# A change to a kernel

A Trainium2 kernel in raw Bass. Each change is traced through the code before it is run; then its result is given, and at the end why.

## The inputs

From the reference program:

~~~python
D_MODEL = 1024
BATCH = 1
SEQ = 256
DEPTH = 2
HY_WIDTH = 768
HY_EMB = 33
HY_FFN = 64
HY_FAST_DECAY_PCT = 0.3
HY_SLOW_DECAY_PCT = 1.5
HY_TARGET = 1e-2
HEAD_DIM = 64
ATT_GROUPS = ((128, 1), (512, 4), (2048, 16))
HEADS_PER_GROUP = 4
N_HEADS = HEADS_PER_GROUP * len(ATT_GROUPS)
ATT_WIDTH = N_HEADS * HEAD_DIM
ATT_OUT = HEADS_PER_GROUP * HEAD_DIM
ROPE_THETA = 10000.0
N_BRANCHES = 2
IN_SPLITS = (3 * HY_WIDTH, ATT_WIDTH, ATT_WIDTH, ATT_WIDTH, D_MODEL, D_MODEL)
IN_COLS = sum(IN_SPLITS)
N_EXPERTS = 16
N_GROUPS = 4
EXPERTS_PER_GROUP = N_EXPERTS // N_GROUPS
TOP_K = 2
D_EXPERT = 512
NORM_EPS = 1e-6
MASK_VALUE = -1e30
kernel_name = "hybrid_hyena_dilated_attn_grouped_moe_encoder"
_drawn_inputs = setup_inputs
def setup_inputs(seed: int = 0) -> dict:
    key = jax.random.key(seed)
    ks = iter(jax.random.split(key, 32))
    def nrm(shape, scale):
        return jax.random.normal(next(ks), shape, jnp.float32) * scale
    D, E, F = D_MODEL, N_EXPERTS, D_EXPERT
    C3 = 3 * HY_WIDTH
    return {
        "x": nrm((BATCH, SEQ, D), 1.0),
        "c": nrm((BATCH, D), 1.0),
        "norm1_g": 1.0 + nrm((DEPTH, D), 0.02),
        "norm2_g": 1.0 + nrm((DEPTH, D), 0.02),
        "w_ada": nrm((DEPTH, D, 6 * D), D ** -0.5),
        "b_ada": nrm((DEPTH, 6 * D), 0.02),
        "w_in": nrm((DEPTH, D, IN_COLS), D ** -0.5),
        "w_sc": nrm((DEPTH, 3, C3), 3 ** -0.5),
        "b_sc": nrm((DEPTH, C3), 0.02),
        "hf_w1": nrm((DEPTH, HY_EMB, HY_FFN), HY_EMB ** -0.5),
        "hf_b1": nrm((DEPTH, HY_FFN), 0.1),
        "hf_w2": nrm((DEPTH, HY_FFN, HY_FFN), HY_FFN ** -0.5),
        "hf_b2": nrm((DEPTH, HY_FFN), 0.1),
        "hf_w3": nrm((DEPTH, HY_FFN, HY_FFN), HY_FFN ** -0.5),
        "hf_b3": nrm((DEPTH, HY_FFN), 0.1),
        "hf_w4": nrm((DEPTH, HY_FFN, 2 * HY_WIDTH), 0.01),
        "hf_freq": 1.0 + nrm((DEPTH, HY_FFN), 0.01),
        "hy_bias": nrm((DEPTH, HY_WIDTH), 0.5),
        "w_br_h": nrm((DEPTH, HY_WIDTH, D), HY_WIDTH ** -0.5),
        "w_br_a": nrm((DEPTH, ATT_OUT, D), ATT_OUT ** -0.5),
        "w_out": nrm((DEPTH, D, D), D ** -0.5),
        "router_w": nrm((D, E), D ** -0.5),
        "router_bias": nrm((E,), 0.01),
        "moe_w1": nrm((DEPTH, E, D, F), D ** -0.5),
        "moe_w3": nrm((DEPTH, E, D, F), D ** -0.5),
        "moe_w2": nrm((DEPTH, E, F, D), F ** -0.5),
        "final_g": 1.0 + nrm((D,), 0.02),
    }
def setup_inputs(seed=0):
    import zlib
    import numpy as np
    out = dict(_drawn_inputs(seed))
    spreads = {}
    factors = {'hf_freq': 8.0, 'final_g': 2.796}
    for name, (base, spread) in spreads.items():
        noise = np.random.default_rng([zlib.crc32(name.encode()), seed]).standard_normal(out[name].shape)
        drawn = base * np.exp(spread * noise) if base else spread * noise
        out[name] = __import__('jax').numpy.asarray(drawn.astype(out[name].dtype))
    for name, factor in factors.items():
        out[name] = (out[name] * factor).astype(out[name].dtype)
    return out
~~~

## The kernel

This version passes the check below. Parts that the changes do not touch are left out, as marked.

~~~python
from collections import deque
from contextlib import ExitStack
import numpy as np
import concourse.bass as bass
from concourse import mybir
F32 = mybir.dt.float32
I32 = mybir.dt.int32
ALU = mybir.AluOpType
ACT = mybir.ActivationFunctionType
AX = mybir.AxisListType
P = 128
D = 1024
SEQ = 256
DEPTH = 2
NT = SEQ // P
ND = D // P
HY = 768
NH_CH = HY // P
# ... lines 19 to 21 left out
HD = 64
HALF = HD // 2
GROUPS = 3
HPG = 4
# ... lines 26 to 30 left out
CLASS = SEQ // CLASSES
KEYS = SEQ + 2 * CLASS
UNITS = NT * HPG
NE = 16
# ... lines 35 to 38 left out
NF = FE // P
# ... lines 40 to 51 left out
W = 512
HW2 = HY // 2
TAPS = SEQ + 1
FOLD = P + 1
SCALE = HD ** -0.5
N_ADA = 6 * D // W
IN_A = 9
N_EARLY = 4
N_LATE = 10
# ... lines 61 to 66 stand in the diff
C_ID = 0
C_ONE = C_ID + P
C_T = C_ONE + P
# ... lines 70 to 108 left out
    at, back, g = np.arange(P) + 0.5, np.arange(FOLD), np.arange(P)
# ... lines 110 to 167 left out
def trunk_kernel(nc, t, out):
    with ExitStack() as ctx:
        def sb(name, shape, dt=F32):
            return ctx.enter_context(nc.sbuf_tensor(name, shape, dt))
        def sem(name):
            return ctx.enter_context(nc.semaphore(name))
# ... lines 174 to 177 left out
        hT = sb("hT", [P, ND, SEQ])
        g2b = sb("g2b", [P, D])
        LATE = 2 * 8 * W
        wide = sb("wide", [P, LATE + 2 * SEQ + 2 * HW2 + TAPS + ND * 32 + (DEPTH + 2) * FFN])
        late = deque((SEQ * 2, HW2, 3 * P, TAPS, ND * 32, DEPTH * FFN, FFN, FFN))
        at = [LATE]
# ... lines 184 to 187 left out
        hy = wide[:, 0:2 * 8 * W - D]
# ... lines 189 to 198 left out
        x0T = hy[:, 5 * HY:5 * HY + NH_CH * SEQ].rearrange("p (c n) -> p c n", c=NH_CH)
# ... lines 200 to 208 left out
        router = sb("router", [P, ND, NE])
# ... lines 210 to 215 left out
        n2 = sb("n2", [P, DEPTH, ND])
        hvT = sb("hvT", [DEPTH * FFN, 4])
        modT = sb("modT", [P, 6 * ND])
        A1 = sb("A1", [P, ND])
        A2 = sb("A2", [P, ND])
# ... lines 221 to 226 left out
        hrow = stat[0:4, 4:8, :].rearrange("k a b -> k (a b)")
        shifted = stat[:, 4:8, :].rearrange("p a b -> p (a b)").rearrange("p (k e) -> p k e", k=ND)
        shift_sum, shift_logit = stat[:, 8, 0:NE], stat[:, 9, 0:NE]
        crow = stat[0:ND, 8:12, :].rearrange("k a b -> k (a b)")
# ... lines 231 to 233 left out
        AREA = 6656
        area = sb("area", [P, AREA])
# ... lines 236 to 264 left out
        ztok = xn[:, :, :].rearrange("p t d -> p (t d)")[:, 0:NT * HY].rearrange("p (t c) -> p t c", t=NT)
        sg = xn[:, :, :].rearrange("p t d -> p (t d)").rearrange("p (b t n) -> p b t n", b=2, t=NT)
        cut[0] = 0
# ... lines 268 to 273 stand in the diff
        selg = [region(NT * P).rearrange("p (t s) -> p t s", t=NT) for _ in range(2)]
# ... lines 275 to 281 left out
        rt = [region(NT * NE) for _ in range(13)]
        rb = [r.rearrange("p (t e) -> p t e", t=NT) for r in rt]
        g4 = [r.rearrange("p (t g e) -> p t g e", t=NT, g=NG) for r in rt]
        score, biased, tA, tB, oh1, oh2, oh, gate_, pos_, ahead, top, logit, tC = range(13)
# ... lines 286 to 300 left out
        routerA = turned_in[:, 0:ND * 32].rearrange("p (k e) -> p k e", k=ND)
        part = turned_in[:, ND * 32:].rearrange("p (t s) -> p t s", t=NT)
# ... lines 303 to 317 left out
        bank = [ctx.enter_context(nc.psum_tensor(f"bank{i}", [P, 512], F32)) for i in range(8)]
        ident = cst[:, C_ID:C_ID + P]
# ... lines 320 to 327 left out
        ones = cst[:, C_ONE:C_ONE + P]
# ... lines 329 to 354 left out
        s_out = sem("s_out")
# ... lines 356 to 372 stand in the diff
        p_kt = sem("p_kt")
# ... lines 374 to 387 left out
        p_v = sem("p_v")
# ... lines 389 to 393 left out
        p_pt = sem("p_pt")
# ... lines 395 to 402 left out
        v_y = sem("v_y")
# ... lines 404 to 427 stand in the diff
        v_order = sem("v_order")
# ... lines 429 to 467 left out
        for L in range(DEPTH):
# ... lines 469 to 472 left out
        def place_blocks():
            landings = [0] * len(halves)
            free = [(u, None) for u in range(EXTRA)]
            for key in loads:
# ... lines 477 to 484 stand in the diff
                        free.append((TAIL, None))
                    u, old = free.pop(0)
# ... lines 487 to 490 left out
                else:
                    at = {u: i for i, (u, _) in enumerate(free)}
# ... lines 493 to 495 left out
                    free = [f for f in free if f[0] // 2 != r]
# ... lines 497 to 501 left out
        def slot(L, kind, b, half=None):
            space, u, value, _ = plan[L, kind, b, half]
            return space, slot_in[u], value
        def released(L, kind, b, half):
# ... lines 506 to 509 left out
            if kind == "in":
                if b < 4:
# ... lines 512 to 522 stand in the diff
            if half == 0:
# ... lines 524 to 554 left out
        def _(sp):
            sp.dma_start(zpos[0:EMB, :], t["zpos"]).then_inc(s_mlp, 16)
            sp.dma_start(hw1[:, :, :], t["hf_w1"].rearrange("l k n -> k l n")).then_inc(s_mlp, 16)
            for n, name in ((0, "hf_b1"), (3, "hf_freq")):
                sp.dma_start(hrow[n:n + 1, :], t[name].rearrange("(a l) n -> a (l n)", a=1)).then_inc(s_mlp, 16)
            for n in range(2):
                sp.dma_start(rates[32 * n:32 * n + 1, :], t["decay"][n:n + 1, :]).then_inc(s_rates, 16)
            for L, kind, b, half in loads:
                _, u, _, olds = plan[L, kind, b, half]
                dst, landing, _ = slot(L, kind, b, half)
                for old in olds:
                    if old:
# ... lines 567 to 581 stand in the diff
                elif kind == "brh":
                    sp.dma_start(dst[:, 0:NH_CH * W].rearrange("p (k f) -> p k f", f=W),
                                 t["w_br_h"][L, :, b * W:(b + 1) * W].rearrange("(k p) f -> p k f", p=P))\
                      .then_inc(landing, 16)
                elif kind == "moe":
                    s, m, e = b
                    if (m, e, half) == (0, 0, 0) and s >= len(FIXED):
                        if s == len(FIXED):
                            sp.wait_ge(v_order, L + 1)
# ... lines 591 to 610 left out
        def _(pool):
# ... lines 612 to 625 left out
            for L in range(DEPTH):
# ... lines 627 to 637 left out
                for n, g in ((2, g1b), (5, g2b)):
                    pool.dma_start(g[:, :], t["b_ada"][L, n * D:(n + 1) * D].rearrange("(a n) -> a n", a=1)
                                   .to_broadcast([P, D])).then_inc(s_gbias, 16)
                pool.wait_ge(v_sh, 2 * L + 1)
                settle(pool)
                for j in range(4):
                    half = slice(64 * (j % 2), 64 * (j % 2) + 64)
# ... lines 645 to 651 stand in the diff
                            src = t["hf_w4"][1, :, b * HY + n * HW2:b * HY + (n + 1) * HW2]
                            if (b, n) == (1, 1):
                                src = src.rearrange("k (a f) -> k a f", f=P)
                            pool.dma_start(hw4(1, b, n), src).then_inc(s_taps, 16)
            pool.wait_ge(p_up, DEPTH * STEPS * 2)
            settle(pool)
            pool.dma_start(fing, t["final_g"].rearrange("(a n) -> a n", a=1).to_broadcast([P, D])).then_inc(s_fing, 16)
            pool.wait_ge(s_out, 64)
        @block.tensor
        def _(pe):
            def mm(dst, lhsT, rhs, start, stop):
                return pe.matmul(dst, lhsT, rhs, start=start, stop=stop, skip_group_check=True)
# ... lines 664 to 669 left out
            for L in range(DEPTH):
# ... lines 671 to 674 left out
                def block_of(kind, b):
                    return landed(kind, b)[:, :].rearrange("p (k f) -> p k f", f=W)
                def ada_post(n, l=L):
                    pe.wait_ge(v_ada, l * N_ADA + n + 1)
                    part = acc(l, n)
                    if n // 2 in (2, 5):
                        q = (n // 2 == 5) * 2 + n % 2
                        if q >= 1:
                            pe.wait_ge(v_mod, l * 4 + q)
                        elif l == 0:
                            pe.wait_ge(a_ks, 8)
                        mm(bank[7 if n < N_LATE else 1][:, :], ones, part, True, True).then_inc(p_mod, 1)
                    elif n // 2 in (3, 4):
                        j = 32 * (n - 6)
                        mm(bank[6][j:j + 32, :], ones[:, 0:32], part, True, True).then_inc(p_mod, 1)
                    else:
                        for j in range(4):
                            last = mm(bank[0 if l else 6][:, n * 4 + j:n * 4 + j + 1], part[:, j * P:(j + 1) * P],
                                      ones[:, 0:1], True, True)
                        last.then_inc(p_mod, 1)
# ... lines 695 to 719 left out
                def taps(u, l):
# ... lines 721 to 727 left out
                    first = (0, FOLD)[lt] if b == 0 else (1, P)[lt]
                    dst = filter_bank(l, n)[:, 0:HW2]
                    if (l, b, n) == (1, 1, 1):
                        dst = dst.rearrange("p (a f) -> p a f", f=P)
# ... lines 732 to 741 left out
# ... lines 742 to 753 stand in the diff
# ... lines 754 to 770 left out
# ... lines 771 to 777 stand in the diff
                    ada_post(0)
                    ada_post(1)
# ... lines 780 to 914 left out
                def values(u):
                    tt, hh = u // HPG, u % HPG
                    pe.wait_ge(a_pt, L * UNITS + u + 1)
                    rows, cols = slice(hh % 2 * HD, hh % 2 * HD + HD), slice(hh * HD, (hh + 1) * HD)
# ... lines 919 to 925 left out
# ... lines 926 to 932 stand in the diff
                    if half:
                        last.then_inc(p_gate, 1)
# ... lines 935 to 942 left out
                for u in range(UNITS):
# ... lines 944 to 946 left out
                    if u in (2, 4):
                        ada_post(N_LATE + (u - 2) // 2)
# ... lines 949 to 979 stand in the diff
                        pe.wait_ge(v_br, L * 8 + 6 + k // 2)
# ... lines 981 to 1023 left out
# ... lines 1024 to 1033 stand in the diff
                mm(bank[6][:, 0:NE], ones, rb[oh][:, 1, :], False, True).then_inc(p_pos, 1)
# ... lines 1035 to 1110 left out
                def next_filter(s, spot):
# ... lines 1112 to 1117 left out
                        taps(u, L + 1)
# ... lines 1119 to 1125 stand in the diff
                        pe.wait_ge(a_selT, L * STEPS + s)
# ... lines 1127 to 1187 left out
        def _(sc):
            sc.dma_start(cst[:, 0:C_CT], t["cst"][:, 0:C_CT]).then_inc(s_id, 16)
            for n, name in ((1, "hf_b2"), (2, "hf_b3")):
                sc.dma_start(hrow[n:n + 1, :], t[name].rearrange("(a l) n -> a (l n)", a=1)).then_inc(s_mlp, 16)
            sc.dma_start(crow, t["c"][0, :].rearrange("(k p) -> k p", p=P)).then_inc(s_c, 16)
# ... lines 1193 to 1199 stand in the diff
                def squares():
# ... lines 1201 to 1242 left out
                for tt in range(NT):
                    for half in range(2):
                        sc.wait_ge(p_zt, L * 4 + 2 * tt + half + 1)
                        sc.activation(ztok[:, tt, half * HW2:(half + 1) * HW2],
                                      bank[tt * 2 + half][:, 0:HW2], ACT.Copy).then_inc(a_zt, 1)
# ... lines 1248 to 1252 left out
                    last.then_inc(a_p, 1)
# ... lines 1254 to 1263 stand in the diff
                weigh(0)
# ... lines 1265 to 1267 left out
                for u in range(UNITS):
                    sc.wait_ge(p_pt, L * UNITS + u + 1)
                    if u:
                        sc.wait_ge(p_o, L * UNITS + u)
                    sc.activation(pT, bank[5][:, 0:KEYS], ACT.Copy).then_inc(a_pt, 1)
                    if u % 2:
                        open_gate(u // 4, u // 2 % 2)
                sc.wait_ge(p_o, (L + 1) * UNITS)
                for c in range(2):
                    last = sc.activation(yatT[:, c, :].rearrange("p (j r) -> p r j", r=CLASSES),
# ... lines 1278 to 1286 stand in the diff
                      .then_inc(a_mt, 1)
# ... lines 1288 to 1298 left out
                def keep_part(tt):
                    sc.wait_ge(p_part, L * NT + tt + 1)
                    sc.activation(part[:, tt, :], bank[tt][:, 0:P], ACT.Copy).then_inc(a_part, 1)
# ... lines 1302 to 1308 left out
                square_part(1, 1).then_inc(a_chain, 1)
# ... lines 1310 to 1322 stand in the diff
                                             bias=modT[:, 3 * ND + k:3 * ND + k + 1], scale=A2[:, k:k + 1])
# ... lines 1324 to 1400 left out
        def _(dv):
# ... lines 1402 to 1411 left out
            def link(ins):
                count[0] += 1
                ins.then_inc(v_chain, 1)
                dv.wait_ge(v_chain, count[0])
            for L in range(DEPTH):
# ... lines 1417 to 1422 left out
                def ada_part(n, k, l=L, kind="ada"):
                    w, landing, value = slot(L, kind, n)
                    part, c = acc(l, n), cpad[:, k, 0:1]
                    wk = w[:, k * W:(k + 1) * W]
                    if k == 0:
                        dv.wait_ge(landing, value)
                        if n >= 2 or kind == "next":
                            dv.wait_ge(p_mod, l * N_ADA + n - 1)
                        link(dv.tensor_scalar(part, wk, c, None, ALU.mult))
                    elif k < ND - 1:
                        link(dv.scalar_tensor_tensor(part, wk, c, part, ALU.mult, ALU.add))
                    else:
                        dv.scalar_tensor_tensor(part, wk, c, part, ALU.mult, ALU.add).then_inc(v_ada, 1)
# ... lines 1436 to 1474 left out
                def shift_and_scale(l):
                    dv.wait_ge(p_mod, l * N_ADA + N_EARLY)
                    cols = slice(0, 2 * ND)
                    link(dv.tensor_tensor(modT[:, cols], bank[0 if l else 6][:, cols], bT[:, l, cols], ALU.add))
                    dv.scalar_tensor_tensor(A1[:, :], modT[:, ND:2 * ND], 1.0, vTs[l][:, R_N1:R_N1 + ND],
                                            ALU.add, ALU.mult).then_inc(v_A1, 1)
                    dv.wait_ge(v_A1, l + 1)
# ... lines 1482 to 1494 left out
                def nyquist_row(l):
                    dv.wait_ge(a_ks, (l + 1) * 8)
                    link(dv.tensor_copy(KX[:, :], Kr[:, 0, :]))
                    dv.tensor_copy(KX[0:1, :], Ks[0:1, 0, :]).then_inc(v_kx, 1)
# ... lines 1499 to 1505 stand in the diff
                    dv.wait_ge(a_c, 1)
# ... lines 1507 to 1514 left out
                    decayed(1, 0)
# ... lines 1516 to 1522 stand in the diff
                                   bank[6][:, DEPTH * P:DEPTH * P + DEPTH * 6 * ND]).then_inc(v_vec, 1)
# ... lines 1524 to 1531 left out
                for c in range(NSC):
                    dv.wait_ge(a_u, L * NSC + c + 1)
                    dst = x0T[:, c, :] if c < NH_CH else zvT[:, c - NH_CH, :] if c < 2 * NH_CH else tmp[:, 0:SEQ]
                    src = bank[c % 4]
# ... lines 1536 to 1564 left out
                def second_shift_and_scale():
                    dv.wait_ge(s_gbias, L * 96 + 96)
# ... lines 1567 to 1575 stand in the diff
                def rope(g):
                    dv.wait_ge(p_qk, L * 6 + g + 1)
                    dst = (qr if g < GROUPS else kr)[:, g % GROUPS, :, :]
                    src = bank[4 + g % 2]
# ... lines 1580 to 1657 left out
                for tt in range(NT):
# ... lines 1659 to 1695 stand in the diff
                    link(dv.tensor_tensor(mtmp, bank[2 * n + tt][:, :], g1b[:, cols], ALU.mult))
                    dv.tensor_tensor(x[:, tt, cols], x[:, tt, cols], mtmp, ALU.add).then_inc(v_wo, 1)
# ... lines 1698 to 1713 left out
                link(dv.reciprocal(rs[:, :], rs[:, :]))
# ... lines 1715 to 1730 stand in the diff
                                      b3.unsqueeze(3).to_broadcast(groups4), ALU.is_gt))
                link(dv.tensor_tensor(better[1], better[0], upper.unsqueeze(1).to_broadcast(groups4), ALU.mult))
# ... lines 1733 to 1740 left out
                link(dv.tensor_tensor(ahead_g[1], ahead_g[0], upper.unsqueeze(1).to_broadcast(among), ALU.mult))
                link(dv.tensor_tensor(ahead_g[2], ahead_g[1], ahead_g[1].rearrange("p t g h -> p t h g"), ALU.subtract))
# ... lines 1743 to 1750 stand in the diff
                link(dv.reciprocal(mx, mx))
                link(dv.tensor_tensor(rb[gate_], rb[gate_], mx.unsqueeze(2).to_broadcast([P, NT, NE]), ALU.mult))
# ... lines 1753 to 1938 left out
~~~

## The check

Each version is built for the chip and then run in the instruction-level simulator with its race detector on. The run must end, and the outputs must be finite and agree with the reference within bounds. A version can fail by a data race, a semaphore race, a deadlock, NaN or inf, wrong values, a read of memory that it has not written, or a refusal by the build. The simulator fills memory that was never written with NaN and refuses most reads of bytes that still belong to an earlier tile.

## Change 1, to the kernel above

~~~diff
--- before.py
+++ after.py
@@ -61,6 +61,8 @@
 FILTER_C = 5
 TAPS_STEP, SPECTRA_STEP = 3, 5
 RING = 6
+SEVEN = 4
+HW = W // 2
 EXTRA = 2 * RING
 TABLE, TAIL, ROWS = EXTRA + 4, EXTRA + 5, EXTRA + 6
 LAST = {(0, EXTRA): 3, (0, EXTRA + 1): 3, (0, EXTRA + 2): 1, (0, EXTRA + 3): 1, (1, EXTRA + 2): 3, (1, EXTRA + 3): 3}
@@ -268,6 +270,18 @@
         merged = region(NT * D).rearrange("p (t d) -> p t d", t=NT)
         mT = xn[:, :, :].rearrange("p t d -> p (t d)").rearrange("p (k n) -> p k n", k=ND)
         mtmp = region(W)
+        keep1, keep5 = [area[:, AREA - 4 * W + b * HW:AREA - 4 * W + (b + 1) * HW] for b in range(2)]
+        both16, both15 = mtmp[:, 0:HW], mtmp[:, HW:W]
+        def chunks(a, n):
+            return a.rearrange("p (k n) -> p k n", n=n)
+        half_h, half_d = NH_CH // 2, ND // 2
+        sums_x = [chunks(hy[:, at:at + half_h * P], P)
+                  for at in (4 * HY, 4 * HY + half_h * P, 5 * HY + NH_CH * SEQ, 5 * HY + NH_CH * SEQ + half_h * P)]
+        sums_h = [chunks(hy[:, 12 * W:13 * W], P), chunks(hy[:, 13 * W:14 * W], P),
+                  chunks(area[:, AREA - W:AREA], P), chunks(hy[:, 10 * W:11 * W], P)]
+        mixed_h = [chunks(hy[:, b * HY:(b + 1) * HY], HW) for b in range(3)]
+        mixed_d = [chunks(area[:, mtmp_end:mtmp_end + 2 * W], HW) for mtmp_end in (2 * D + W, 2 * D + 3 * W)]\
+            + [chunks(hy[:, 8 * W:10 * W], HW)]
         cut[0] = 0
         hg = hT[:, :, 0:P]
         sel = region(NT * P).rearrange("p (t s) -> p t s", t=NT)
@@ -356,17 +370,14 @@
         s_fing = sem("s_fing")
         v_chain = sem("v_chain")
         a_chain = sem("a_chain")
-        p_c = sem("p_c")
+        p_rows = sem("p_rows")
         v_c = sem("v_c")
         a_c = sem("a_c")
-        p_vec = sem("p_vec")
-        p_hv = sem("p_hv")
         v_vec = sem("v_vec")
         v_ada = sem("v_ada")
         p_mod = sem("p_mod")
         v_mod = sem("v_mod")
         v_A1 = sem("v_A1")
-        v_A2 = sem("v_A2")
         p_fil = sem("p_fil")
         v_fu = sem("v_fu")
         a_fh = sem("a_fh")
@@ -404,24 +415,26 @@
         p_gate = sem("p_gate")
         a_gate = sem("a_gate")
         p_br = sem("p_br")
+        p_sev = sem("p_sev")
+        a_sev = sem("a_sev")
+        v_sev = sem("v_sev")
+        v_sum = sem("v_sum")
+        v_mix = sem("v_mix")
         v_br = sem("v_br")
         p_mt = sem("p_mt")
         a_mt = sem("a_mt")
         p_wo = sem("p_wo")
         v_wo = sem("v_wo")
         v_sh = sem("v_sh")
-        p_sh = sem("p_sh")
+        p_shift_lg = sem("p_shift_lg")
         v_ra = sem("v_ra")
         v_sse = sem("v_sse")
         v_xT = sem("v_xT")
         a_xT = sem("a_xT")
         p_part = sem("p_part")
         a_part = sem("a_part")
-        v_lg = sem("v_lg")
-        a_xn = sem("a_xn")
-        p_lg = sem("p_lg")
-        a_lg = sem("a_lg")
-        v_oh = sem("v_oh")
+        v_lg_oh = sem("v_lg_oh")
+        a_score_xn = sem("a_score_xn")
         p_pos = sem("p_pos")
         v_layer = sem("v_layer")
         v_fin = sem("v_fin")
@@ -477,8 +490,9 @@
                 L, kind, b, half = key
                 if kind == "moe":
                     if (b, half) == ((0, 0, 0), 0):
-                        free = [(u, None) for u in (TABLE, EXTRA, EXTRA + 1, EXTRA + 2)]\
-                            + [f for f in free if f[0] < EXTRA] + [(EXTRA + 3, None)]
+                        ringed = [f for f in free if f[0] < EXTRA]
+                        free = [(u, None) for u in (TABLE, EXTRA, EXTRA + 1)]\
+                            + ringed[:RING] + [(EXTRA + 2, None)] + ringed[RING:] + [(EXTRA + 3, None)]
                         if L + 1 == DEPTH:
                             free.insert(12, (ROWS, None))
                     if (b, half) == ((0, 1, 0), 0):
@@ -512,11 +526,14 @@
                     return p_u, L * NSC + 4 * b + 4
                 if b < 7:
                     return p_qk, L * 6 + 2 * b - 7
-                return (p_v, L * 3 + (1, 3)[b - 7]) if b < IN_A else (p_gate, L * 8 + 2 * (b - IN_A) + 2)
+                if b < IN_A:
+                    return p_v, L * 3 + (1, 3)[b - 7]
+                q = b - IN_A
+                return (p_gate, L * 4 + 2 * q + 2) if q < 2 else (p_sev, (L * SEVEN + q) * 7 + 6)
             if kind == "brh":
-                return p_br, L * 8 + 2 * b + 2
+                return p_sev, (L * SEVEN + b) * 7 + 6
             if kind == "bra":
-                return p_br, L * 8 + 8
+                return p_br, L * 4 + 4
             if kind == "out":
                 return p_wo, L * 4 + 2 * b + 2
             s, m, _ = b
@@ -567,15 +584,17 @@
                         done, value = released(*old)
                         sp.wait_ge(done, value)
                     elif u == TABLE:
-                        sp.wait_ge(p_br, L * 8 + 1)
+                        sp.wait_ge(p_sev, L * SEVEN * 7 + 1)
                     elif u == ROWS:
-                        sp.wait_ge(p_br, L * 8 + 8)
+                        sp.wait_ge(p_br, L * 4 + 4)
                     elif u == TAIL:
                         sp.wait_ge(v_sel, L * STEPS + 2)
                     elif u == EXTRA + 3:
                         sp.wait_ge(v_wo, (L + 1) * 4)
+                    elif u == EXTRA + 2:
+                        sp.wait_ge(p_sev, (L + 1) * SEVEN * 7)
                     elif u >= EXTRA:
-                        sp.wait_ge(p_br, L * 8 + 4)
+                        sp.wait_ge(p_sev, (L * SEVEN + 2) * 7)
                 if kind == "bra":
                     sp.dma_start(dst[:, 0:2 * D].rearrange("p (k f) -> p k f", f=D),
                                  t["w_br_a"][L, :, :].rearrange("(k p) f -> p k f", p=P)).then_inc(landing, 16)
@@ -645,7 +664,7 @@
                     pool.dma_start(modT[half, (3 + j // 2) * ND:(4 + j // 2) * ND],
                                    mod_rows[32 * j:32 * j + 1, :].rearrange("a (p k) -> a p k", k=ND)).then_inc(s_gbias, 16)
                 if L + 1 < DEPTH:
-                    pool.wait_ge(p_lg, L + 1)
+                    pool.wait_ge(p_shift_lg, 2 * L + 2)
                     settle(pool)
                     for b in range(2):
                         for n in range(2):
@@ -742,12 +761,12 @@
                 if L == 0:
                     pe.wait_ge(s_id, 16)
                     pe.wait_ge(s_mlp, 16 * N_MLP)
-                    pe.transpose(bank[4][:, 0:4], hrow, ident[0:4, 0:4]).then_inc(p_hv, 1)
+                    pe.transpose(bank[4][:, 0:4], hrow, ident[0:4, 0:4]).then_inc(p_rows, 1)
                     mm(bank[7][:, 0:TAPS], hw1[:, :, :].rearrange("k l n -> k (l n)"), zpos[0:EMB, :], True, True)\
                         .then_inc(p_fil, 1)
                     keep_clock(3, 3)
                     pe.wait_ge(s_c, 16)
-                    pe.transpose(bank[0][:, 0:ND], crow, ident[0:ND, 0:ND]).then_inc(p_c, 1)
+                    pe.transpose(bank[0][:, 0:ND], crow, ident[0:ND, 0:ND]).then_inc(p_rows, 1)
                     pe.wait_ge(s_mlp23, 16 * 2)
                     for s, w in ((1, hw2), (2, hw3)):
                         pe.wait_ge(a_fh, s)
@@ -771,7 +790,7 @@
                     for l in range(DEPTH):
                         pe.transpose(bank[6][:, l * P:l * P + R_ALL], vrows[l][:, :], ident[0:R_ALL, 0:R_ALL])
                     pe.transpose(bank[6][:, DEPTH * P:DEPTH * P + DEPTH * 6 * ND], brow[:, :],
-                                 ident[0:DEPTH * 6 * ND, 0:DEPTH * 6 * ND]).then_inc(p_vec, 1)
+                                 ident[0:DEPTH * 6 * ND, 0:DEPTH * 6 * ND]).then_inc(p_rows, 1)
                     keep_clock(3, 4)
                     ada(2)
                     pe.wait_ge(v_vec, 4)
@@ -926,7 +945,7 @@
                 def gate(q, tt, half):
                     w = block_of("in", IN_A + q)
                     if q >= 1 and half == 0:
-                        pe.wait_ge(a_gate, L * 8 + 2 * q + tt - 1)
+                        pe.wait_ge(a_gate, L * 12 + 2 * q + tt - 1)
                     for k in range(4 * half, 4 * half + 4):
                         last = mm(bank[(7, 4)[tt]][:, :], hT[:, k, tt * P:(tt + 1) * P], w[:, k, :],
                                   k == 0, k == ND - 1)
@@ -949,31 +968,72 @@
                     if u == 5:
                         pe.wait_ge(v_sh, 2 * L + 2)
                         pe.wait_ge(v_mod, (L + 1) * 4)
-                        mm(bank[1][:, 0:NE], ones, shift_sum, True, True).then_inc(p_sh, 1)
+                        mm(bank[1][:, 0:NE], ones, shift_sum, True, True).then_inc(p_shift_lg, 1)
                 if L + 1 < DEPTH:
                     ada_post(0, L + 1)
+                def seven(i, w, src, sums, mixed, kc):
+                    n = L * SEVEN + i
+                    X, Y, V = (bank[b][:, 0:HW] for b in (2, 3, 7))
+                    def product(dst, left, right, start):
+                        for k in range(kc):
+                            last = mm(dst, left(k), right(k), start and k == 0, k == kc - 1)
+                        last.then_inc(p_sev, 1)
+                    def of(h, tt):
+                        return lambda k: src[:, h * kc + k, tt * P:(tt + 1) * P]
+                    def whole(h, c):
+                        return lambda k: w[:, h * kc + k, c * HW:(c + 1) * HW]
+                    def summed(j):
+                        return lambda k: sums[j][:, k, :]
+                    def combined(j):
+                        return lambda k: mixed[j][:, k, :]
+                    if i:
+                        pe.wait_ge(v_sev, n * 4 - 1)
+                    if i > 2:
+                        pe.wait_ge(a_gate, L * 12 + 5)
+                    product(X, of(0, 0), whole(0, 0), True)
+                    pe.wait_ge(v_sum, L * 8 + i // 2 * 4 + 1)
+                    pe.wait_ge(v_mix, n * 4 + 1)
+                    product(Y, summed(0), combined(0), True)
+                    if i:
+                        pe.wait_ge(v_sev, n * 4)
+                    else:
+                        pe.wait_ge(a_gate, L * 12 + 3)
+                    pe.wait_ge(v_sum, L * 8 + i // 2 * 4 + 2)
+                    pe.wait_ge(v_mix, n * 4 + 2)
+                    product(V, summed(1), combined(1), True)
+                    pe.wait_ge(a_sev, n * 2 + 1)
+                    product(X, of(1, 0), whole(1, 0), False)
+                    pe.wait_ge(v_sum, L * 8 + i // 2 * 4 + 3)
+                    pe.wait_ge(v_mix, n * 4 + 3)
+                    pe.wait_ge(v_sev, n * 4 + 1)
+                    product(V, summed(2), whole(0, 1), False)
+                    pe.wait_ge(v_sum, L * 8 + i // 2 * 4 + 4)
+                    pe.wait_ge(a_sev, n * 2 + 2)
+                    product(Y, summed(3), whole(1, 1), False)
+                    pe.wait_ge(v_mix, n * 4 + 4)
+                    pe.wait_ge(v_sev, n * 4 + 2)
+                    product(V, of(1, 1), combined(2), False)
                 def branch(q, w, src, ks, o):
                     for tt in range(NT):
-                        if q >= 1:
-                            pe.wait_ge(v_br, L * 8 + 2 * q + tt - 1)
+                        pe.wait_ge(v_br, L * 8 + 2 * q + tt - 1)
                         for k in range(ks):
-                            last = mm(bank[2 + tt][:, :], src[:, k, tt * P:(tt + 1) * P], w[:, k, o:o + W],
+                            last = mm(bank[(1, 4)[tt]][:, :], src[:, k, tt * P:(tt + 1) * P], w[:, k, o:o + W],
                                       k == 0, k == ks - 1)
                         last.then_inc(p_br, 1)
                 for q in range(2):
                     wv = landed("brh", q)[:, 0:NH_CH * W].rearrange("p (k f) -> p k f", f=W)
-                    branch(q, wv, x0T, NH_CH, 0)
-                    if L + 1 < DEPTH:
-                        ada_post(1 + q, L + 1)
+                    seven(q, wv, x0T, sums_x, mixed_h, half_h)
+                    if L + 1 < DEPTH and q == 0:
+                        ada_post(1, L + 1)
                 for q in (2, 3):
-                    for tt in range(NT):
-                        gate(q, tt, 0)
-                        gate(q, tt, 1)
-                        if L + 1 < DEPTH and (q, tt) == (2, 1):
-                            ada_post(3, L + 1)
+                    seven(q, block_of("in", IN_A + q), hT, sums_h, mixed_d, half_d)
+                if L + 1 < DEPTH:
+                    ada_post(2, L + 1)
                 wv = landed("bra", 0)[:, 0:2 * D].rearrange("p (k f) -> p k f", f=D)
                 pe.wait_ge(a_yat, L + 1)
                 branch(2, wv, yatT, 2, 0)
+                if L + 1 < DEPTH:
+                    ada_post(3, L + 1)
                 branch(3, wv, yatT, 2, W)
                 for k in range(ND):
                     if k % 4 == 0:
@@ -1024,10 +1084,10 @@
                 for tt in range(NT):
                     pe.wait_ge(a_part, L * NT + tt + 1)
                     last = mm(bank[2][:, tt * NE:(tt + 1) * NE], part[:, tt, :], fold, True, True)
-                last.then_inc(p_lg, 1)
+                last.then_inc(p_shift_lg, 1)
                 keep_clock(3, 9)
                 keep_clock_short(3, 3)
-                pe.wait_ge(v_oh, L + 1)
+                pe.wait_ge(v_lg_oh, 2 * L + 2)
                 mm(bank[5][:, 0:2 * NE], tri, rt[oh], True, False)
                 mm(bank[5][:, NE:2 * NE], ones, rb[oh][:, 0, :], False, True).then_inc(p_pos, 1)
                 mm(bank[6][:, 0:NE], ones, rb[oh][:, 0, :], True, False)
@@ -1119,7 +1179,7 @@
                     for u in spectra_in(L, s, spot):
                         spectrum(u, L + 1)
                 keep_clock_short(7, 2)
-                pe.wait_ge(a_xn, L + 1)
+                pe.wait_ge(a_score_xn, 2 * L + 2)
                 gather(0)
                 for s in range(STEPS):
                     if s:
@@ -1193,7 +1253,7 @@
             for tt in range(NT):
                 sc.dma_start(x[:, tt, :], t["x"][0, tt * P:(tt + 1) * P, :]).then_inc(s_x, 16)
             sc.dma_start(cst[:, C_CT:C_IC], t["cst"][:, C_CT:C_IC]).then_inc(s_tab, 16)
-            sc.wait_ge(p_c, 1)
+            sc.wait_ge(p_rows, 2)
             sc.activation(stat[:, 0, 0:ND], bank[0][:, 0:ND], ACT.Sigmoid).then_inc(a_c, 1)
             for L in range(DEPTH):
                 vT = vTs[L]
@@ -1254,10 +1314,24 @@
                 def keep_values(n, dst, src):
                     sc.wait_ge(p_v, L * 3 + n + 1)
                     sc.activation(dst.rearrange("p a n -> p (a n)"), src[:, :], ACT.Copy).then_inc(a_v, 1)
+                def keep_products(i):
+                    n = L * SEVEN + i
+                    if i:
+                        sc.wait_ge(v_br, L * 8 + 2 * min(i, 2))
+                    if i > 2:
+                        sc.wait_ge(a_gate, L * 12 + 8)
+                    for j, (kept, b) in enumerate(((keep1, 2), (keep5, 3))):
+                        sc.wait_ge(p_sev, n * 7 + j + 1)
+                        sc.activation(kept, bank[b][:, 0:HW], ACT.Copy).then_inc(a_sev, 1)
+                def open_quarters(i):
+                    n = L * SEVEN + i
+                    sc.wait_ge(p_sev, n * 7 + 4)
+                    sc.activation(sg[:, i % 2, 0, 0:HW], bank[2][:, 0:HW], ACT.Sigmoid).then_inc(a_gate, 1)
+                    for j, (src, tt, c) in enumerate(((both15, 1, 1), (both16, 0, 1), (keep1, 1, 0))):
+                        sc.wait_ge(v_sev, n * 4 + 2 + j)
+                        sc.activation(sg[:, i % 2, tt, c * HW:(c + 1) * HW], src, ACT.Sigmoid).then_inc(a_gate, 1)
                 def open_gate(q, tt):
-                    if q >= 2:
-                        sc.wait_ge(v_br, L * 8 + 2 * (q - 2) + tt + 1)
-                    sc.wait_ge(p_gate, L * 8 + 2 * q + tt + 1)
+                    sc.wait_ge(p_gate, L * 4 + 2 * q + tt + 1)
                     sc.activation(sg[:, q % 2, tt, :], bank[(7, 4)[tt]][:, :], ACT.Sigmoid).then_inc(a_gate, 1)
                 sc.wait_ge(v_qk, (L + 1) * 6)
                 keep_values(0, v0, bank[6])
@@ -1278,9 +1352,10 @@
                                          bank[6][:, c * SEQ:(c + 1) * SEQ].rearrange("p (r j) -> p r j", r=CLASSES),
                                          ACT.Copy)
                 last.then_inc(a_yat, 1)
-                for q in (2, 3):
-                    for tt in range(NT):
-                        open_gate(q, tt)
+                for i in range(SEVEN):
+                    keep_products(i)
+                    if i >= 2:
+                        open_quarters(i)
                 for j in range(4):
                     sc.wait_ge(p_mt, L * 4 + j + 1)
                     sc.activation(mT[:, 2 * j:2 * j + 2, :].rearrange("p k n -> p (k n)"), bank[(5, 6, 7, 4)[j]][:, :], ACT.Copy)\
@@ -1310,13 +1385,13 @@
                 root(1).then_inc(a_sq, 1)
                 keep_xT(1)
                 keep_part(1)
-                sc.wait_ge(v_lg, L + 1)
-                sc.activation(rt[score], rt[logit], ACT.Sigmoid).then_inc(a_lg, 1)
+                sc.wait_ge(v_lg_oh, 2 * L + 1)
+                sc.activation(rt[score], rt[logit], ACT.Sigmoid).then_inc(a_score_xn, 1)
                 for tt in range(NT):
                     last = sc.activation(xn[:, tt, :].rearrange("p (k m) -> p k m", k=ND),
                                          x[:, tt, :].rearrange("p (m k) -> p k m", k=ND), ACT.Copy,
                                          scale=rs[:, tt:tt + 1])
-                last.then_inc(a_xn, 1)
+                last.then_inc(a_score_xn, 1)
                 def rows_to_h():
                     for k in range(4):
                         last = sc.activation(hg[:, k, :], bank[2][:, k * P:(k + 1) * P], ACT.Identity,
@@ -1499,7 +1574,7 @@
                     dv.wait_ge(v_kx, l * 2 + 1)
                     dv.memset(Ks[0:1, 0, :], 0.0).then_inc(v_kx, 1)
                 if L == 0:
-                    dv.wait_ge(p_hv, 1)
+                    dv.wait_ge(p_rows, 1)
                     dv.tensor_copy(hvT[:, :], bank[4][:, 0:4]).then_inc(v_vec, 1)
                     dv.wait_ge(v_vec, 1)
                     angle(0)
@@ -1516,7 +1591,7 @@
                     ada_copy(1)
                     decayed(2, 0)
                     decayed(3, 0)
-                    dv.wait_ge(p_vec, 1)
+                    dv.wait_ge(p_rows, 3)
                     for l in range(DEPTH):
                         dv.tensor_copy(vTs[l][:, :], bank[6][:, l * P:l * P + R_ALL]).then_inc(v_vec, 1)
                     dv.tensor_copy(bT[:, :, :].rearrange("p l k -> p (l k)"),
@@ -1567,9 +1642,8 @@
                     cols = slice(3 * ND, 5 * ND)
                     link(dv.tensor_tensor(modT[:, cols], modT[:, cols], b2[:, L, :, :].rearrange("p a k -> p (a k)"),
                                           ALU.add))
-                    dv.scalar_tensor_tensor(A2[:, :], modT[:, 4 * ND:5 * ND], 1.0, n2[:, L, :],
-                                            ALU.add, ALU.mult).then_inc(v_A2, 1)
-                    dv.wait_ge(v_A2, L + 1)
+                    link(dv.scalar_tensor_tensor(A2[:, :], modT[:, 4 * ND:5 * ND], 1.0, n2[:, L, :],
+                                            ALU.add, ALU.mult))
                     link(dv.tensor_tensor(shifted, router[:, :, :],
                                           modT[:, 3 * ND:4 * ND].unsqueeze(2).to_broadcast([P, ND, NE]), ALU.mult))
                     dv.tensor_reduce(shift_sum, shifted.rearrange("p k e -> p e k"), AX.X, ALU.add).then_inc(v_sh, 1)
@@ -1659,37 +1733,123 @@
                     softmax(tt)
                 second_shift_and_scale()
                 ada_parts(N_LATE, 0, 2 * ND)
+                def next_part(i):
+                    if L + 1 < DEPTH:
+                        ada_part(i // ND, i % ND, L + 1, "next")
+                def next_sums(n):
+                    for k in range(ND):
+                        next_part(n * ND + k)
+                def operands(i):
+                    if i < 2:
+                        return x0T, sums_x, mixed_h, half_h, "brh", i
+                    return hT, sums_h, mixed_d, half_d, "in", IN_A + i
+                def sum_of(i, j):
+                    src, sums, _, kc, _, _ = operands(i)
+                    lo, hi = slice(0, kc), slice(kc, 2 * kc)
+                    a11, a12, a21, a22 = (src[:, h, tt * P:(tt + 1) * P] for tt in range(NT) for h in (lo, hi))
+                    a, b, op = ((a21, a22, ALU.add), (sums[0], a11, ALU.subtract), (a11, a21, ALU.subtract),
+                                (a12, sums[1], ALU.subtract))[j]
+                    if j in (1, 3):
+                        dv.wait_ge(v_sum, L * 8 + i // 2 * 4 + j)
+                    dv.tensor_tensor(sums[j], a, b, op).then_inc(v_sum, 1)
+                def mix(i, j):
+                    _, _, mixed, kc, kind, b = operands(i)
+                    n = L * SEVEN + i
+                    w, landing, value = slot(L, kind, b)
+                    w = w[:, 0:2 * kc * W].rearrange("p (k f) -> p k f", f=W)
+                    lo, hi = slice(0, kc), slice(kc, 2 * kc)
+                    b11, b12, b21, b22 = (w[:, h, c * HW:(c + 1) * HW] for h in (lo, hi) for c in range(2))
+                    if j == 0:
+                        dv.wait_ge(landing, value)
+                    else:
+                        dv.wait_ge(v_mix, n * 4 + j)
+                    if i and j < 2:
+                        dv.wait_ge(p_sev, (n - 1) * 7 + 2 + j)
+                    if i and j == 3:
+                        dv.wait_ge(p_sev, n * 7)
+                    dst, a, b = ((mixed[0], b12, b11), (mixed[1], b22, mixed[0]), (b12, b22, b12),
+                                 (mixed[2], b21, mixed[1]))[j]
+                    dv.tensor_tensor(dst, a, b, ALU.subtract).then_inc(v_mix, 1)
+                def first_sums(i):
+                    n = L * SEVEN + i
+                    if i > 2:
+                        dv.wait_ge(a_gate, L * 12 + 7)
+                    dv.wait_ge(a_sev, n * 2 + 1)
+                    dv.wait_ge(p_sev, n * 7 + 3)
+                    dv.tensor_tensor(both16, bank[7][:, 0:HW], keep1, ALU.add).then_inc(v_sev, 1)
+                    dv.wait_ge(a_sev, n * 2 + 2)
+                    link(dv.tensor_tensor(both15, keep1, keep5, ALU.add))
+                def merge(i, tt, c, part):
+                    cols = slice(i * W + c * HW, i * W + (c + 1) * HW)
+                    return dv.tensor_tensor(merged[:, tt, cols], part, sg[:, i, tt, c * HW:(c + 1) * HW], ALU.mult)
+                def quarter(i, j):
+                    n = L * SEVEN + i
+                    dst, b, tt, c = ((both15, 7, 1, 1), (both16, 3, 0, 1), (keep1, 7, 1, 0))[j]
+                    dv.wait_ge(p_sev, n * 7 + 5 + j)
+                    dv.wait_ge(v_sev, n * 4 + 1)
+                    dv.tensor_tensor(dst, bank[b][:, 0:HW], dst, ALU.add).then_inc(v_sev, 1)
+                    if i < 2:
+                        dv.wait_ge(v_sev, n * 4 + 2 + j)
+                        last = merge(i, tt, c, dst)
+                        if j:
+                            last.then_inc(v_br, 1)
+                        else:
+                            merge(i, 0, 0, bank[2][:, 0:HW])
+                def block_in_seven(i, parts):
+                    at = [parts[0]]
+                    def fill(n):
+                        for _ in range(min(n, parts[1] - at[0])):
+                            next_part(at[0])
+                            at[0] += 1
+                    mix(i, 3)
+                    first_sums(i)
+                    if i == 2:
+                        sum_of(2, 3)
+                    if i < 3:
+                        mix(i + 1, 0)
+                    fill(1)
+                    quarter(i, 0)
+                    if i < 3:
+                        mix(i + 1, 1)
+                    fill(2)
+                    quarter(i, 1)
+                    if i < 3:
+                        mix(i + 1, 2)
+                    if i == 1:
+                        sum_of(2, 2)
+                    fill(2)
+                    quarter(i, 2)
+                    fill(ND)
+                for j in range(4):
+                    sum_of(0, j)
                 ada_gate(N_LATE)
+                for j in range(2):
+                    sum_of(2, j)
                 ada_gate(N_LATE + 1)
-                def next_sums(first, stop):
-                    for n in range(first, stop if L + 1 < DEPTH else first):
-                        for k in range(ND):
-                            ada_part(n, k, L + 1, "next")
-                next_sums(0, 1)
-                dv.wait_ge(p_sh, L + 1)
+                next_sums(0)
+                dv.wait_ge(p_shift_lg, 2 * L + 1)
                 link(dv.tensor_copy(shift_logit, bank[1][:, 0:NE]))
-                next_sums(1, 2)
-                for q in range(4):
-                    if q == 1:
-                        next_sums(2, 3)
-                    if q == 2:
-                        next_sums(3, N_EARLY)
-                        if L + 1 < DEPTH:
-                            shift_and_scale(L + 1)
-                        link(dv.memset(routerA, 0.0))
-                        dv.tensor_tensor(routerA[:, :, 0:NE], router[:, :, :],
-                                         A2[:, :].unsqueeze(2).to_broadcast([P, ND, NE]), ALU.mult).then_inc(v_ra, 1)
+                next_sums(1)
+                dv.wait_ge(p_pt, L * UNITS + 4)
+                for j in range(3):
+                    mix(0, j)
+                block_in_seven(0, (2 * ND, 2 * ND + 3))
+                block_in_seven(1, (2 * ND + 3, 2 * ND + 5))
+                block_in_seven(2, (2 * ND + 5, 3 * ND + 1))
+                block_in_seven(3, (3 * ND + 1, 4 * ND))
+                for q in (2, 3):
                     for tt in range(NT):
-                        dv.wait_ge(a_gate, L * 8 + 2 * q + tt + 1)
-                        dv.wait_ge(p_br, L * 8 + 2 * q + tt + 1)
+                        dv.wait_ge(a_gate, L * 12 + 4 + 4 * (q - 2) + 3 + tt)
+                        dv.wait_ge(p_br, L * 4 + 2 * (q - 2) + tt + 1)
                         cols = slice((q % 2) * W, (q % 2 + 1) * W)
-                        if q < 2:
-                            dv.tensor_tensor(merged[:, tt, cols], bank[2 + tt][:, :], sg[:, q % 2, tt, :], ALU.mult)\
-                              .then_inc(v_br, 1)
-                        else:
-                            link(dv.tensor_tensor(mtmp, bank[2 + tt][:, :], sg[:, q % 2, tt, :], ALU.mult))
-                            dv.tensor_tensor(merged[:, tt, cols], merged[:, tt, cols], mtmp, ALU.add).then_inc(v_br, 1)
-                            dv.wait_ge(v_br, L * 8 + 2 * q + tt + 1)
+                        link(dv.tensor_tensor(mtmp, bank[(1, 4)[tt]][:, :], sg[:, q % 2, tt, :], ALU.mult))
+                        dv.tensor_tensor(merged[:, tt, cols], merged[:, tt, cols], mtmp, ALU.add).then_inc(v_br, 1)
+                        dv.wait_ge(v_br, L * 8 + 2 * q + tt + 1)
+                if L + 1 < DEPTH:
+                    shift_and_scale(L + 1)
+                link(dv.memset(routerA, 0.0))
+                dv.tensor_tensor(routerA[:, :, 0:NE], router[:, :, :],
+                                 A2[:, :].unsqueeze(2).to_broadcast([P, ND, NE]), ALU.mult).then_inc(v_ra, 1)
                 def add_to_x(n, tt):
                     dv.wait_ge(p_wo, L * 4 + 2 * n + tt + 1)
                     cols = slice(n * W, (n + 1) * W)
@@ -1715,16 +1875,16 @@
                 link(dv.scalar_tensor_tensor(ss[:, :], ss[:, :], -0.5, rs[:, :], ALU.mult, ALU.mult))
                 link(dv.tensor_tensor(ss[:, :], ss[:, :], rs[:, :], ALU.mult))
                 link(dv.scalar_tensor_tensor(rs[:, :], ss[:, :], 1.5, rs[:, :], ALU.add, ALU.mult))
-                dv.wait_ge(p_lg, L + 1)
+                dv.wait_ge(p_shift_lg, 2 * L + 2)
                 for tt in range(NT):
                     last = dv.scalar_tensor_tensor(rb[logit][:, tt, :], bank[2][:, tt * NE:(tt + 1) * NE],
                                                    rs[:, tt:tt + 1], shift_logit, ALU.mult, ALU.add)
-                last.then_inc(v_lg, 1)
+                last.then_inc(v_lg_oh, 1)
                 def per_group(r):
                     return r.rearrange("p (a e) -> p a e", e=EPG)
                 groups4 = [P, NT * NG, EPG, EPG]
                 among = [P, NT, NG, NG]
-                dv.wait_ge(a_lg, L + 1)
+                dv.wait_ge(a_score_xn, 2 * L + 1)
                 link(dv.tensor_tensor(rb[biased], rb[score], rbias[:, :].unsqueeze(1).to_broadcast([P, NT, NE]), ALU.add))
                 b3 = per_group(rt[biased])
                 link(dv.tensor_tensor(better[0], b3.unsqueeze(2).to_broadcast(groups4),
@@ -1743,8 +1903,8 @@
                 link(dv.tensor_reduce(grank, ahead_g[2], AX.X, ALU.add))
                 link(dv.tensor_tensor(chosen, grank, once.unsqueeze(1).to_broadcast([P, NT, NG]), ALU.is_lt))
                 chosen4 = chosen.rearrange("p t g -> p (t g)").unsqueeze(2).to_broadcast([P, NT * NG, EPG])
-                dv.tensor_tensor(per_group(rt[oh]), per_group(rt[top]), chosen4, ALU.mult).then_inc(v_oh, 1)
-                dv.wait_ge(v_oh, L + 1)
+                dv.tensor_tensor(per_group(rt[oh]), per_group(rt[top]), chosen4, ALU.mult).then_inc(v_lg_oh, 1)
+                dv.wait_ge(v_lg_oh, 2 * L + 2)
                 mx = stat[:, 7, 0:NT]
                 link(dv.tensor_tensor(rt[gate_], rt[oh], rt[score], ALU.mult))
                 link(dv.tensor_reduce(mx, rb[gate_], AX.X, ALU.add))
~~~

### Trace

1. Hunks in order.
 - Constants: SEVEN=4, HW=256.
 - Buffers: `keep1`, `keep5` in `area`; `both16, both15` inside `mtmp`; `sums_*` and `mixed_*` over `hy` and `area`.
 - Semaphores: p_c/p_vec/p_hv merge into p_rows, p_sh/p_lg into p_shift_lg, v_lg/v_oh into v_lg_oh, a_lg/a_xn into a_score_xn. v_A2 goes; p_sev, a_sev, v_sev, v_sum, v_mix are new.
 - Plan: expert slot order and release values.
 - Pool: wait on p_shift_lg.
 - PE: `seven` replaces branches 0, 1 and gates 2, 3, on banks 2, 3, 7. `branch` moves to banks 1 and 4; the next-layer `ada_post` calls move.
 - ScalarE: `keep_products`, `open_quarters`.
 - VectorE: sums, mixes, quarters, new order of the next-layer parts; `shift_and_scale(L + 1)` moves behind the merge loop.
 - Router: renamed waits.

2. Algebra. S1=a21+a22, S2=S1-a11, S3=a11-a21, S4=a12-S2. T1=b12-b11, T2=b22-T1, T3=b22-b12 (in place on b12), and mixed[2]=b21-T2. X = a11·b11 + a12·b21 = c11. V passes through P6, P6+P7, then P6+P7+a22·(b21-T2). Y goes from P5 to P5+S4·b22. `both15`=P1+P5 gains P6+P7, giving c22 (tt 1, c 1). `both16`=P1+P6 gains P5+P3, giving c12. `keep1` gains the last V, giving c21. These last three destinations match the tuple in `quarter`, so the algebra closes.

3. Merged semaphores. p_rows rises three times, all from PE: 1 for hrow, 2 for crow, 3 for brow; the waits are 1, 2, 3. p_shift_lg is 2L+1 for the shift sum and 2L+2 for the logits. v_lg_oh and a_score_xn each have one producer engine and the values 2L+1 and 2L+2. A PE increment arrives in program order, since matmuls complete in order by the Trainium skill page on TensorE. Closed.

4. Space and layout. The names place `mtmp` at 2048..2560 of `area`, mixed_d at 2560..3584 and 3584..4608, keep1 at 4608..4864, keep5 at 4864..5120, and sums_h[2] at 6144..6656 = AREA. In `hy`, sums_x take 3072..3840 and 5376..6144, x0T takes 3840..5376, and sums_h[0..1] take 6144..7168. mixed_d[2] at 4096..5120 lies over x0T, but `mix(2, 3)` waits `p_sev, n * 7`, after seven(1). sums_h[3] at 5120..5632 is written after first_sums(2), which also follows seven(1). Closed. The earlier tenants of these ranges are left out.

5. PSUM in `seven`. v_sev per call: 1 both16, 2 quarter 0, 3 quarter 1, 4 quarter 2. For i=1 at L=0, X waits v_sev 3. Bank 2's last reader, `merge(i, 0, 0, bank[2]...)`, was issued before quarter 1's add; that queue is strict FIFO. V waits v_sev 4. The second X product waits a_sev 2n+1 and the second Y product a_sev 2n+2. The second V product waits v_sev 4n+1, the third 4n+2. For i=3, `a_gate, L * 12 + 5` covers ScalarE's read of bank 2. For i=0, bank 7 is covered by a_gate 3. These banks close.

6. Weight release. Product 6 releases the block. Could `mix(i, 3)` still be reading b21? Product 5 waits v_sev 4n+1, from an add issued after mix(i, 3) on the same FIFO engine, and product 6 follows product 5. That closes it. mixed[0] and mixed[1] are rewritten behind products 2 and 3 of the previous call, and mixed[2] behind product 7.

7. Progress. Next part n=2 waits p_mod 13, which is ada_post(0, 1), issued before seven(0). Next part n=3 starts at index 24 in block 2 and waits 14, posted after seven(0). ada_post(2) and ada_post(3) come after the parts they need. No cycle appears in the printed lines; the load order is left out.

8. a_gate counts. Four come from `open_gate`; then i=2 gives 5 (bank 2), 6 (both15), 7 (both16), 8 (keep1), and i=3 gives 9, 10, 11, 12. The merge loop waits `L * 12 + 4 + 4 * (q - 2) + 3 + tt`: q=2 gives 7 and 8, q=3 gives 11 and 12. For the sigmoid values this is right: sg[0,0] is complete at 7 and sg[0,1] at 8.

9. What about the scratch in that loop? `link(dv.tensor_tensor(mtmp, bank[(1, 4)[tt]]...` writes all 512 columns of `mtmp`, and `both16, both15 = mtmp[:, 0:HW], mtmp[:, HW:W]`. At i=3 ScalarE reads both15 for a_gate 10 and both16 for a_gate 11. VectorE at q=2, tt=0 has waited only for a_gate 7, already reached in first_sums(3). Is another path ordering them? The other wait is p_br 1. PE reaches it through seven(3), ada_post(2), a_yat and v_br 3. Seven(3) waits on ScalarE only through a_gate 5 and a_sev, ada_post(2) waits v_ada, and a_yat was raised before keep_products. None follows open_quarters(3). Quarters 0 to 2 of i=3 wait p_sev and v_sev; the filler parts wait no ScalarE semaphore in the printed lines. So ScalarE's reads and VectorE's write of `mtmp` are unordered, in each layer.

10. By contrast, first_sums(3) waits a_gate 7 before rewriting both halves, and keep_products(3) waits a_gate 8 before rewriting keep1. The hazard was covered for i=2 to i=3, not for i=3 to the merge loop.

11. Bank 0. ada_post(n, 1) writes bank 0, which `shift_and_scale(1)` reads, now after the eighth v_br. PE waits v_br 8 at k=4 of the merged transposes, and the output product for n=0, tt=0 goes to bank 0, as `bank[2 * n + tt]` in add_to_x shows. In the printed lines nothing makes PE wait for that read; the output product's own waits are left out, so this is a second, weaker suspicion.

12. mT over sg: j=0 and j=1 overwrite sg[0] after v_br 6, j=2 and j=3 overwrite sg[1] after v_br 8. Closed. Banks 1 and 4 in `branch` wait v_br 3 to 6, and bank 4's older ScalarE read lies behind a_gate 5. Closed.

13. Weighing. Arithmetic and counts hold. The certain gap is `mtmp`: VectorE overwrites both15 and both16 with no wait for a_gate 10 and 11, although timing may usually let ScalarE read first. A race detector that works from ordering should report it first in layer 0, with bank 0 as a possible companion. The forecast is a data race.

Verdict before the run: it fails with a data race (chance of passing: 12 in 100).

### Result

The version failed with a data race.

~~~text
RaceCondition: Single-core race (core 0)
WRITE(area) without proper synchronization with prior op READ(area) which is Activation instruction #93, but this WRITE is only synchronized with Activation instructions through #90.
Prior Instruction I-6288 : ACT Activation wait:S[v_sev]>=15 out=[dt.float32@xn_set+1280:[[2048, 128], [1, 256]]] in=[dt.float32@area_set+2048:[[6656, 128], [1, 256]], 0, 1, 0] func=ActivationFunctionType.Sigmoid  update:S[a_gate]++1
Current Instruction I-7732 : DVE TensorTensor wait:S[p_br]>=1 out=[dt.float32@area_set+2048:[[6656, 128], [1, 512]]] in=[dt.float32@bank1_set:[[512, 128], [1, 512]], dt.float32@xn_set:[[2048, 128], [1, 512]]] op=AluOpType.mult  update:S[v_chain]++1
~~~

## Trying a fix

Step 9 found this. I-6288 is the `both16` sigmoid of i=3, `v_sev` 15 and `a_gate` 11; I-7732 is the `mtmp` product at `p_br` 1, ordered only through #90. The merge must wait for 11. Step 11's bank 0 read likely needs ordering before `v_br` 8.

~~~diff
--- before.py
+++ after.py
@@ -1839,6 +1839,8 @@
                 block_in_seven(3, (3 * ND + 1, 4 * ND))
                 for q in (2, 3):
+                    if q == 3 and L + 1 < DEPTH:
+                        shift_and_scale(L + 1)
                     for tt in range(NT):
-                        dv.wait_ge(a_gate, L * 12 + 4 + 4 * (q - 2) + 3 + tt)
+                        dv.wait_ge(a_gate, L * 12 + 11 + (q - 2) * tt)
                         dv.wait_ge(p_br, L * 4 + 2 * (q - 2) + tt + 1)
                         cols = slice((q % 2) * W, (q % 2 + 1) * W)
@@ -1846,6 +1848,4 @@
                         dv.tensor_tensor(merged[:, tt, cols], merged[:, tt, cols], mtmp, ALU.add).then_inc(v_br, 1)
                         dv.wait_ge(v_br, L * 8 + 2 * q + tt + 1)
-                if L + 1 < DEPTH:
-                    shift_and_scale(L + 1)
                 link(dv.memset(routerA, 0.0))
                 dv.tensor_tensor(routerA[:, :, 0:NE], router[:, :, :],
~~~

The waits become 11, 11, 11, 12, so both `mtmp` halves are read before the first product, and each `sg` half is still complete. Quarters 0 and 1 of i=3 were issued earlier, so 11 is reachable. `shift_and_scale` at q=3 needs `ada_post(3, L + 1)`, which PE issues before `branch(3)`, so no cycle appears. Its bank 0 read now precedes `v_br` 8. Left-out tenants of `area` and `hy`, or layer 1, may still hide a fault. Chance of passing: 70 in 100.

The patched version passed the check.

The run confirms that the four waits 11, 11, 11, 12 cure the `mtmp` fault in the simulator; the patched version was not run on a chip. The moved `shift_and_scale(L + 1)` rests on a guess at the output product's left-out waits. No run tested it alone, so the need for it is not proven. It gives up part of the change's order: in layer 0 `shift_and_scale(L + 1)` now runs ahead of the `q` = 3 merges instead of behind the whole loop. Those merges followed `ada_post(3, L + 1)` before the patch too, since PE issues it ahead of `branch(3)`.

## Why change 1 failed

The count 7 covers `sg[:, 0, 0, :]`, the operand that the first merge consumes, but not the scratch that it overwrites. ScalarE is strict FIFO and an engine-attached increment fires on completion, so count 11 puts both reads of `mtmp` before that write. Before the change there was no `both15` or `both16`: the gate sigmoids read banks 7 and 4.

The deciding rule is in the Trainium skill's big-picture page: engines are ordered only by semaphores, and unsynced access to the same memory is a real hazard. A chip could therefore feed wrong values to the second gate, though timing may usually hide it; not run.

The trace in hindsight. Step 9 decided it, with the real pair of engines and both halves of `mtmp`. The message names only one of the two reads; the `both15` read, count 10, is just as unguarded by the printed waits. Step 8's counts recount correctly, and step 10 rightly sets this merge apart from the guarded rewrites.

Step 11's bank 0 doubt rested on left-out waits of the output product. The patched version moves that read ahead of `v_br` 8, so its pass does not show whether the failing version raced there too. Step 4 left earlier tenants of the ranges open and step 7 the load order; the pass reports no fault there.

To carry over. When a change makes another engine read a scratch buffer, check the next writer of that buffer against that engine's last read. A wait computed for the operand it consumes may be too low for the buffer it overwrites.
